# A change to a kernel

A Trainium2 kernel in Tile for eight cores. Each change is traced through the code before it is run; then its result is given, and at the end why.

## The inputs

From the reference program:

~~~python
D_MODEL = 1024
BATCH = 1
SEQ = 256
DEPTH = 4
GRID_W = 64
CTX_LEN = 256
N_MIXERS = 3
N_MLA_LAYERS = (DEPTH + 2) // 3
N_NA_LAYERS = (DEPTH + 1) // 3
N_SWA_LAYERS = DEPTH // 3
D_FF = -(-8 * D_MODEL // (3 * 256)) * 256
NORM_EPS = 1e-6
ROPE_THETA = 10000.0
NEG_INF = -1e30
Q_BLOCK = 128
MLA_HEADS = D_MODEL // 128
MLA_Q_LORA = D_MODEL // 4
MLA_KV_LORA = D_MODEL // 4
MLA_NOPE = 128
MLA_ROPE = 64
MLA_V = 128
NA_HEADS = D_MODEL // 64
NA_HEAD_DIM = 64
NA_WIN_ROWS = 8
NA_WIN_COLS = 16
SWA_HEADS = D_MODEL // 64
SWA_KV_HEADS = SWA_HEADS // 8
SWA_HEAD_DIM = 64
SWA_WINDOW = 128
SWA_BLOCK = 128
kernel_name = "hybrid_mla_na_swa_dit_trunk"
_drawn_inputs = setup_float32
def setup_float32(seed: int = 0) -> dict:
    key = jax.random.key(0)
    keys = iter(jax.random.split(key, 32))
    D = D_MODEL
    def normal(shape, std=1.0):
        return jax.random.normal(next(keys), shape, jnp.float32) * std
    def weight(shape, fan_in, gain=1.0):
        return normal(shape, gain * fan_in ** -0.5)
    def norm_gain(shape):
        return 1.0 + normal(shape, 0.05)
    return {
        "x": normal((BATCH, SEQ, D)),
        "c": normal((BATCH, D)),
        "ctx": normal((BATCH, CTX_LEN, D)),
        "c_ctx": normal((D,)),
        "w_mod": weight((DEPTH, D, 6 * D), D, 0.5),
        "b_mod": normal((DEPTH, 6 * D), 0.02),
        "g_pre_mix": norm_gain((DEPTH, D)),
        "g_post_mix": norm_gain((DEPTH, D)),
        "g_pre_ffn": norm_gain((DEPTH, D)),
        "g_post_ffn": norm_gain((DEPTH, D)),
        "w_ffn_in": weight((DEPTH, D, 2 * D_FF), D),
        "w_ffn_out": weight((DEPTH, D_FF, D), D_FF),
        "mla_w_in": weight((N_MLA_LAYERS, D, MLA_Q_LORA + MLA_KV_LORA + MLA_ROPE), D),
        "mla_g_q": norm_gain((N_MLA_LAYERS, MLA_Q_LORA)),
        "mla_w_uq": weight((N_MLA_LAYERS, MLA_Q_LORA, MLA_HEADS * (MLA_NOPE + MLA_ROPE)), MLA_Q_LORA),
        "mla_g_kv": norm_gain((N_MLA_LAYERS, MLA_KV_LORA)),
        "mla_w_ukv": weight((N_MLA_LAYERS, MLA_KV_LORA, MLA_HEADS * (MLA_NOPE + MLA_V)), MLA_KV_LORA),
        "mla_w_o": weight((N_MLA_LAYERS, MLA_HEADS * MLA_V, D), MLA_HEADS * MLA_V),
        "na_w_qkv": weight((N_NA_LAYERS, D, 3 * NA_HEADS * NA_HEAD_DIM), D),
        "na_rpb": normal((N_NA_LAYERS, NA_HEADS, 2 * NA_WIN_ROWS - 1, 2 * NA_WIN_COLS - 1), 0.1),
        "na_w_o": weight((N_NA_LAYERS, NA_HEADS * NA_HEAD_DIM, D), NA_HEADS * NA_HEAD_DIM),
        "swa_w_qkv": weight((N_SWA_LAYERS, D, (SWA_HEADS + 2 * SWA_KV_HEADS) * SWA_HEAD_DIM), D),
        "swa_sink": normal((N_SWA_LAYERS, SWA_HEADS), 0.5),
        "swa_w_o": weight((N_SWA_LAYERS, SWA_HEADS * SWA_HEAD_DIM, D), SWA_HEADS * SWA_HEAD_DIM),
    }
def setup_float32(seed=0):
    import zlib
    import numpy as np
    out = dict(_drawn_inputs(seed))
    spreads = {}
    factors = {'mla_g_q': 6.902, 'na_rpb': 8.0, 'swa_sink': 24.796}
    for name, (base, spread) in spreads.items():
        noise = np.random.default_rng([zlib.crc32(name.encode()), seed]).standard_normal(out[name].shape)
        drawn = base * np.exp(spread * noise) if base else spread * noise
        out[name] = jnp.asarray(drawn.astype(out[name].dtype))
    for name, factor in factors.items():
        out[name] = (out[name] * factor).astype(out[name].dtype)
    return out
def setup_inputs():
    return {k: jnp.asarray(v).astype(jnp.bfloat16) for k, v in setup_float32(0).items()}
~~~

## The kernel

This version passes the check below. Parts that the changes do not touch are left out, as marked.

~~~python
import numpy as np
import ml_dtypes
import concourse.bass as bass
import concourse.tile as tile
from concourse import mybir
BF = mybir.dt.bfloat16
F32 = mybir.dt.float32
AF = mybir.ActivationFunctionType
OP = mybir.AluOpType
AX = mybir.AxisListType
GROUP = [list(range(8))]
ALL = ("core_a", "core_b", "hbm")
EPS = 1e-6
NEG = -1e30
T = 32
FF = 352
def input_shard_spec():
    return {
        "x": (None, ALL, None),
        "ctx": (None, ALL, None),
        "w_ffn_out": (None, ALL, None),
        "mla_w_uq": (None, None, ALL),
# ... lines 23 to 37 left out
    ident = np.eye(128)
# ... lines 39 to 48 left out
    nam = np.where((kc[None, :] >= cs[:, None]) & (kc[None, :] < cs[:, None] + 16), 0.0, NEG)
# ... lines 50 to 58 left out
def kernel(tc, ins, outs):
# ... lines 60 to 64 left out
    pid = nc.sync.partition_id()
# ... lines 66 to 68 left out
    with ExitStack() as es:
# ... lines 70 to 77 left out
        def dma(out, in_, depth=2):
            d = nc.sync.dma_start(out=out, in_=in_)
            if len(paced) >= depth:
                tc.add_manual_dep(
                    d.ins,
                    paced[-depth].ins.name,
                    mybir.DependencyInfo(mybir.DependencyClass.Sync, mybir.DependencyReason.DATA),
                    reason="pace",
                )
            paced.append(d)
        qdma = nc.scalar.dma_start
        def c_tile(shape, dt, name):
            return cst.tile(shape, dt, name=name, tag=name)
        def a_tile(shape, dt, tag, bufs=None):
            if bufs is None:
                return act.tile(shape, dt, name=tag, tag=tag)
            return act.tile(shape, dt, name=tag, tag=tag, bufs=bufs)
        def bank(dt=F32):
            return big.tile([128, 512] if dt == F32 else [128, 1024], dt, name="bank", tag="bank")
        small = c_tile([48, 128], BF, "small")
        qdma(out=small[0:8, :], in_=ins["c"][:, :].rearrange("o (k p) -> (o k) p", p=128))
        qdma(out=small[8:16, :], in_=ins["c_ctx"][:].rearrange("(k p) -> k p", p=128))
        tf = c_tile([128, 256], BF, "tf")
        qdma(out=tf[:], in_=first_d[:, :])
        xin = c_tile([64, 1024], BF, "xin")
        qdma(out=xin[32:64, :], in_=ins["ctx"][0, :, :])
        qdma(out=xin[0:32, :], in_=ins["x"][0, :, :])
        graw = c_tile([128, 128], BF, "graw")
        for a, nm in enumerate(["g_pre_mix", "g_post_mix", "g_pre_ffn", "g_post_ffn"]):
            qdma(out=graw[a * 32 : a * 32 + 32, :], in_=ins[nm][:, :].rearrange("l (k p) -> (l k) p", p=128))
        qdma(out=small[40:44, :], in_=ins["mla_g_q"][:, :].rearrange("l (m p) -> (l m) p", p=128))
        qdma(out=small[44:48, :], in_=ins["mla_g_kv"][:, :].rearrange("l (m p) -> (l m) p", p=128))
        ident, ones = tf[:, 0:128], tf[:, 128:256]
        wm0 = wmp.tile([128, 8, 2, 128], BF, name="wmod", tag="wmod")
        src0 = ins["w_mod"][0, :, :].rearrange("(k p) n -> p k n", p=128)
        for m in range(2):
            dma(out=wm0[:, :, m, :], in_=src0[:, :, bass.ds(pid * 128 + m * 1024, 128)], depth=6)
        dma(out=small[16:18, :], in_=ins["b_mod"][0, 0:2048].rearrange("(m n) -> m n", m=2)[:, bass.ds(pid * 128, 128)], depth=6)
        dma(out=small[18:22, :], in_=ins["b_mod"][0, 2048:6144].rearrange("(r m p) -> r m p", m=4, p=128)[bass.ds(pid, 1), :, :].rearrange("r m p -> (r m) p"), depth=6)
        for l in range(1, 4):
            dma(out=small[16 + l * 6 : 22 + l * 6, :], in_=ins["b_mod"][l, :].rearrange("(r m p) -> r m p", m=6, p=128)[bass.ds(pid, 1), :, :].rearrange("r m p -> (r m) p"), depth=6)
        wmod = {}
        def load_wmod(i):
            src = ins["w_mod"][i, :, :].rearrange("(k p) n -> p k n", p=128)
            wmod[i] = []
            base, wid = (2048, 256) if i == 0 else (0, 384)
            for h in range(2):
                w = wmp.tile([128, 8, wid], BF, name="wmod", tag="wmod")
                for kk in range(2):
                    dma(
                        out=w[:, kk * 4 : kk * 4 + 4, :],
                        in_=src[:, kk * 4 : kk * 4 + 4, bass.ds(pid * (2 * wid) + base + h * wid, wid)],
                        depth=4 if i == 0 else 2,
                    )
                wmod[i].append(w)
        tr = c_tile([128, 1344], BF, "tr")
        cs_own = c_tile([128, 2, T], BF, "cs_own")
        mla = []
        def load_mla(j):
            d = {}
            dp = 4 if j == 0 else 2
            d["win"] = wap.tile([128, 8, 576], BF, name="mwin", tag="mwin")
            wsrc = ins["mla_w_in"][j, :, :].rearrange("(k p) n -> p k n", p=128)
            for kk in range(4):
                dma(out=d["win"][:, kk * 2 : kk * 2 + 2, :], in_=wsrc[:, kk * 2 : kk * 2 + 2, :], depth=dp)
            if j == 0:
                dma(out=tr[:], in_=rest_d[:, :], depth=dp)
                dma(out=cs_own[:], in_=cspe_d[:, :].rearrange("p (s n) -> p s n", s=2)[:, :, bass.ds(pid * T, T)], depth=dp)
            d["uq"] = wap.tile([128, 2, 256], BF, name="muq", tag="muq")
            dma(out=d["uq"][:, :, 0:192], in_=ins["mla_w_uq"][j, :, :].rearrange("(k p) n -> p k n", p=128), depth=dp)
            d["ukv"] = wap.tile([128, 2, 256], BF, name="mukv", tag="mukv")
            dma(out=d["ukv"][:], in_=ins["mla_w_ukv"][j, :, :].rearrange("(k p) n -> p k n", p=128), depth=dp)
            d["wo"] = wap.tile([128, 1024], BF, name="mwo", tag="mwo")
            dma(out=d["wo"][:], in_=ins["mla_w_o"][j, :, :], depth=dp)
            d["wpe"] = wap.tile([128, 8, 128], BF, name="mwpe", tag="mwpe")
            mla.append(d)
        def derive_mla(j):
            d = mla[j]
            e = nc.gpsimd if j else nc.vector
            e.tensor_copy(d["wpe"][:, :, 0:64], d["win"][:, :, 512:576])
            e.tensor_copy(d["wpe"][:, :, 64:96], d["win"][:, :, 544:576])
            e.tensor_copy(d["wpe"][:, :, 96:128], d["win"][:, :, 512:544])
            nc.gpsimd.tensor_copy(d["uq"][:, :, 192:224], d["uq"][:, :, 160:192])
            nc.gpsimd.tensor_copy(d["uq"][:, :, 224:256], d["uq"][:, :, 128:160])
        ffn = []
        def load_ffn(i):
            dp = 3 if i == 0 else 2
            w = wfp.tile([128, 8, 2, FF], BF, name="fin", tag="fin")
            src = ins["w_ffn_in"][i, :, :].rearrange("(k p) (g n) -> p k g n", p=128, g=2)
            for g in range(2):
                for kk in range(2):
                    dma(out=w[:, kk * 4 : kk * 4 + 4, g, :], in_=src[:, kk * 4 : kk * 4 + 4, g, bass.ds(pid * FF, FF)], depth=dp)
            wo = wfp.tile([128, 3, 1024], BF, name="fout", tag="fout")
            for kk in range(2):
                dma(out=wo[:, kk, :], in_=ins["w_ffn_out"][i, kk * 128 : kk * 128 + 128, :], depth=dp)
            dma(out=wo[0:96, 2, :], in_=ins["w_ffn_out"][i, 256:352, :], depth=dp)
            ffn.append((w, wo))
        load_mla(0)
        load_wmod(0)
# ... lines 177 to 181 left out
        m0, m1 = tr[:, 1024:1152], tr[:, 1152:1280]
        nam = tr[:, 1280:1344]
        csc = c_tile([128, 1], F32, "csc")
        nc.vector.memset(csc[0:64, :], 1.0)
        nc.vector.memset(csc[64:128, :], 0.0)
# ... lines 187 to 196 left out
        dma(out=nawo[:], in_=ins["na_w_o"][0, :, :])
        braw = c_tile([128, 2, 2, 256], BF, "braw")
        rpb = ins["na_rpb"]
        for h in range(2):
            for qr in range(4):
                src = bass.AP(rpb[:].tensor, h * 465 + (7 - qr) * 31 - 48, [[1, 64], [31, 4], [1, 64]])
                a = qr % 2
                dma(out=braw[a * 64 : a * 64 + 64, h, qr // 2, :].rearrange("p (r c) -> p r c", r=4), in_=src)
        load_ffn(1)
        load_wmod(2)
        sww = c_tile([128, 8, 4, 128], BF, "sww")
        swv = c_tile([128, 8, 64], BF, "swv")
        ssrc = ins["swa_w_qkv"][0, :, :].rearrange("(k p) n -> p k n", p=128)
        dma(out=sww[:, :, 0, :], in_=ssrc[:, :, bass.ds(pid * 128, 128)])
        dma(out=sww[:, :, 2, 0:64], in_=ssrc[:, :, bass.ds(kv * 64 + 1024, 64)])
        dma(out=swv[:], in_=ssrc[:, :, bass.ds(kv * 64 + 1152, 64)])
        swo = c_tile([128, 1024], BF, "swo")
        dma(out=swo[:], in_=ins["swa_w_o"][0, :, :])
        sinkr = c_tile([128, 2], BF, "sinkr")
        dma(out=sinkr[:], in_=ins["swa_sink"][:, :].partition_broadcast(128) if False else bass.AP(ins["swa_sink"][:].tensor, 0, [[0, 128], [1, 2]]))
        load_ffn(2)
        load_wmod(3)
        load_mla(1)
        load_ffn(3)
        bias = c_tile([128, 2, 2, 256], BF, "bias")
        sinkp = c_tile([128, 2], F32, "sinkp")
        nsink = c_tile([128, 2], F32, "nsink")
        def derive_na():
            for h in range(2):
                for qt in range(2):
                    nc.gpsimd.tensor_scalar(out=bias[:, h, qt, :], in0=braw[:, h, qt, :], scalar1=8.0, scalar2=None, op0=OP.mult)
                    nc.gpsimd.tensor_tensor(
                        out=bias[:, h, qt, :].rearrange("p (r c) -> p r c", r=4),
                        in0=bias[:, h, qt, :].rearrange("p (r c) -> p r c", r=4),
                        in1=nam.unsqueeze(1).broadcast_to([128, 4, 64]),
                        op=OP.add,
                    )
        def derive_swa():
            qv = sww[:, :, 0, :].rearrange("p k (h s d) -> p k h s d", h=2, s=2)
            qs = sww[:, :, 1, :].rearrange("p k (h s d) -> p k h s d", h=2, s=2)
            for s in range(2):
                for h in range(2):
                    nc.gpsimd.tensor_copy(qs[:, :, h, s, :], qv[:, :, h, 1 - s, :])
            nc.gpsimd.tensor_copy(sww[:, :, 2, 64:128], sww[:, :, 2, 0:64])
            for h in range(2):
                for s in range(2):
                    nc.gpsimd.tensor_copy(
                        sww[:, :, 3, h * 64 + s * 32 : h * 64 + s * 32 + 32], sww[:, :, 2, (1 - s) * 32 : (1 - s) * 32 + 32]
                    )
            nc.gpsimd.tensor_copy(sinkp[:], sinkr[:])
            nc.gpsimd.tensor_scalar(out=nsink[:], in0=sinkr[:], scalar1=-1.0, scalar2=None, op0=OP.mult)
        ps = bank(BF)
        nc.tensor.transpose(ps[:, 0:48], small[:, :], ident[0:48, 0:48])
        smT = c_tile([128, 48], F32, "smT")
        nc.vector.tensor_copy(smT[:], ps[:, 0:48])
        esc = c_tile([128, 16], F32, "esc")
        nc.scalar.activation(esc[:], smT[:, 0:16], AF.Exp, scale=-1.0)
        nc.vector.tensor_scalar(out=esc[:], in0=esc[:], scalar1=1.0, scalar2=None, op0=OP.add)
        nc.vector.reciprocal(esc[:], esc[:])
        sc = c_tile([128, 8, 2], BF, "sc")
        nc.vector.tensor_tensor(
            out=sc[:].rearrange("p k s -> p s k"),
            in0=esc[:].rearrange("p (s k) -> p s k", s=2),
            in1=smT[:, 0:16].rearrange("p (s k) -> p s k", s=2),
            op=OP.mult,
        )
        psx = bank(BF)
        for k in range(8):
            nc.tensor.transpose(psx[:, k * 64 : k * 64 + 64], xin[:, k * 128 : k * 128 + 128], ident[0:64, 0:64])
        res = {}
        for s, n in enumerate("xc"):
            res[n] = c_tile([128, 8, T], F32, f"res_{n}")
            nc.vector.tensor_copy(res[n][:], psx[:, 0:512].rearrange("p (k t) -> p k t", k=8)[:, :, s * 32 : s * 32 + 32])
        psg = bank(BF)
        nc.tensor.transpose(psg[:, 0:128], graw[:], ident)
        gT = c_tile([128, 4, 4, 8], F32, "gT")
        nc.vector.tensor_copy(gT[:].rearrange("p a l k -> p (a l k)"), psg[:, 0:128])
        vec = [None] * 4
        stb = stp.tile([128, 512], F32, name="st", tag="st")
        stx = {"x": stb[:, 0:256], "c": stb[:, 256:512]}
        idle = stp.tile([128, 512], F32, name="idle", tag="idle")
        def warm(us):
            for _ in range(int(us / 0.107)):
                nc.tensor.matmul(idle[:, 0:256], ident, tf[:, 0:256], start=True, stop=True)
        def mod_part(i, part, ws, cols, nm):
            ps = bank()[:, 0 : nm * 2]
            for m in range(nm):
                for k in range(8):
                    nc.tensor.matmul(ps[:, m * 2 : m * 2 + 2], ws(k, m), sc[:, k, :], start=k == 0, stop=k == 7)
            mt = a_tile([128, 6, 2], F32, "modtx")
            nc.vector.tensor_tensor(
                out=mt[:, 0:nm, :],
                in0=ps.rearrange("p (m s) -> p m s", s=2),
                in1=smT[:, cols : cols + nm].unsqueeze(2).broadcast_to([128, nm, 2]),
                op=OP.add,
            )
            M = c_tile([128, 8, nm * 2], F32, f"mods{i}{part}")
            with tc.collective(replica_groups=GROUP, shared_outs=[M[:]], sems=1, stream="m") as cc:
                (recv,) = cc.sems
                inc = cc.remote_dma_broadcast_einops(
                    M[:], mt[:, 0:nm, :].rearrange("p m s -> p (m s)"), remote_sem=recv, repeat="R p f -> S p R f"
                )
                cc.wait_inc(recv, inc, acquire=[M[:]])
            return M
        bc = lambda ap: ap.unsqueeze(2).broadcast_to([128, 8, T])
        def mod_vecs(i, mv, which):
            g = lambda a: gT[:, a, i, :].unsqueeze(2).broadcast_to([128, 8, 2])
            V = c_tile([128, len(which), 8, 2], F32, f"vec{i}{which}")
            d = vec[i] if vec[i] is not None else {"x": {}, "c": {}}
            for q, w in enumerate(which):
                m, ga, nm = {"A": (1, 0, "Am"), "G": (2, 1, "Gm"), "F": (4, 2, "Af"), "H": (5, 3, "Gf")}[w]
                if w in "AF":
                    nc.vector.scalar_tensor_tensor(out=V[:, q], in0=mv(m), scalar=1.0, in1=g(ga), op0=OP.add, op1=OP.mult)
                else:
                    nc.vector.tensor_tensor(out=V[:, q], in0=mv(m), in1=g(ga), op=OP.mult)
                for s, n in enumerate("xc"):
                    d[n][nm] = bc(V[:, q, :, s])
            for w, m, nm in (("A", 0, "Bm"), ("F", 3, "Bf")):
                if w in which:
                    B = c_tile([128, 8, 2], BF, f"sh{i}{w}")
                    nc.vector.tensor_copy(B[:], mv(m))
                    for s, n in enumerate("xc"):
                        d[n][nm] = bc(B[:, :, s])
            vec[i] = d
        def mods0a():
            M = mod_part(0, "a", lambda k, m: wm0[:, k, m, :], 16, 2)
            mod_vecs(0, lambda m: M[:].rearrange("p r (m s) -> p m r s", s=2)[:, m], "A")
        def mods0b():
            M = mod_part(0, "b", lambda k, m: wmod[0][m // 2][:, k, m % 2 * 128 : m % 2 * 128 + 128], 18, 4)
            v = M[:].rearrange("p r (m s) -> p (r m) s", s=2).rearrange("p (j k) s -> p j k s", j=4)
            mod_vecs(0, lambda m: v[:, m - 2], "GFH")
        def mods(i):
            M = mod_part(i, "", lambda k, m: wmod[i][m // 3][:, k, m % 3 * 128 : m % 3 * 128 + 128], 16 + i * 6, 6)
            v = M[:].rearrange("p r (m s) -> p (r m) s", s=2).rearrange("p (j k) s -> p j k s", j=6)
            mod_vecs(i, lambda m: v[:, m], "AGFH")
        def rstd_of(n, sq, tag):
            q = stq[n] = 1 - stq.get(n, 0)
            st = stx[n][:, q * 32 : 32 + q * 32]
            for b in range(8):
                nc.tensor.matmul(st, ones, sq[:, b, :], start=b == 0, stop=b == 7)
            lr = a_tile([128, T], F32, f"l{tag}")
            r = a_tile([128, T], BF, tag)
            nc.scalar.activation(lr[:], st, AF.Ln, scale=1.0 / 1024.0, bias=epsb[:, 0:1])
            nc.scalar.activation(r[:], lr[:], AF.Exp, scale=-0.5)
            return r
        stq = {}
        def prenorm(n, A, B, first=False):
            sq = a_tile([128, 8, T], BF, f"sq_{n}")
            nc.scalar.activation(sq[:], res[n][:], AF.Square)
            y = a_tile([128, 8, T], BF, f"y_{n}")
            rb = lambda r: r[:].unsqueeze(1).broadcast_to([128, 8, T])
            if first:
                r = rstd_of(n, sq, f"r_{n}")
                nc.vector.tensor_tensor(out=y[:], in0=res[n][:], in1=rb(r), op=OP.mult)
                yield 0.3, 3.0
                yield "need", "mods0a"
                nc.vector.tensor_tensor(out=y[:], in0=y[:], in1=A(), op=OP.mult)
            else:
                nc.vector.tensor_tensor(out=y[:], in0=res[n][:], in1=A(), op=OP.mult)
                r = rstd_of(n, sq, f"r_{n}")
                nc.vector.tensor_tensor(out=y[:], in0=y[:], in1=rb(r), op=OP.mult)
            h = a_tile([128, 8, T], BF, f"h_{n}")
            nc.vector.tensor_tensor(out=h[:], in0=y[:], in1=B(), op=OP.add)
            return h
        def gather(n, src, f):
            ev = a_tile([128, 8, f], BF, f"ev_{n}", 1)
            with tc.collective(replica_groups=GROUP, shared_outs=[ev[:]], sems=1, stream=n) as cc:
                (recv,) = cc.sems
                inc = cc.remote_dma_broadcast_einops(ev[:], src, remote_sem=recv, repeat="R p f -> S p R f")
                cc.wait_inc(recv, inc, acquire=[ev[:]])
            return ev
        def exchange(n, tx):
            rx = a_tile([128, 8, 256], BF, f"rx_{n}", 1)
            with tc.collective(replica_groups=GROUP, shared_outs=[rx[:]], sems=1, stream=n) as cc:
                (recv,) = cc.sems
                inc = cc.remote_dma_broadcast_einops(rx[:], tx[:], remote_sem=recv, rearrange="R p S f -> S p R f")
                cc.wait_inc(recv, inc, acquire=[rx[:]])
            return rx
        def outproj(n, kt):
            tx = a_tile([128, 8, 256], BF, f"tx_{n}", 1)
            txv = tx[:].rearrange("p s (f t) -> p f s t", f=8)
            L = len(kt)
            groups = [(0, 1), (2, 3), (4, 5), (6,), (7,)]
            banks = [None] * 5
            def mm(g, ks, f):
                if banks[g] is None:
                    banks[g] = bank()
                fb = groups[g][f]
                for i in ks:
                    w, a = kt[i]
                    nc.tensor.matmul(
                        banks[g][:, f * 256 : f * 256 + 256], w[:, fb * 128 : fb * 128 + 128], a, start=i == 0, stop=i == L - 1
                    )
# ... lines 390 to 405 left out
            yield 0.1 * 4 * L, 2.4
            return rx
        def residual(n, rx, G):
            sq = a_tile([128, 8, T], BF, f"sq_{n}")
            t1 = a_tile([128, 8, T], BF, f"t1_{n}")
            o = [bank(), bank()]
            for u in range(2):
                for r in range(8):
                    nc.tensor.matmul(o[u][:, 0:128], ident, rx[:, r, u * 128 : u * 128 + 128], start=r == 0, stop=r == 7)
            for u in range(2):
                fs = slice(u * 4, u * 4 + 4)
                ov = o[u][:, 0:128].rearrange("p (f t) -> p f t", f=4)
                if u == 0:
                    nc.scalar.activation(sq[:, fs], ov, AF.Square)
                nc.vector.tensor_tensor(out=t1[:, fs], in0=ov, in1=G[:, fs], op=OP.mult)
                if u == 1:
                    nc.scalar.activation(sq[:, fs], ov, AF.Square)
            yield 0.85, 0.7
            r = rstd_of(n, sq, f"r_{n}")
            nc.vector.tensor_tensor(out=t1[:], in0=t1[:], in1=r[:].unsqueeze(1).broadcast_to([128, 8, T]), op=OP.mult)
            nc.vector.tensor_tensor(out=res[n][:], in0=res[n][:], in1=t1[:], op=OP.add)
            yield 0.25, 1.8
        def ffn_block(n, i, ev):
            w, wo = ffn[i]
            hv = ev[:].rearrange("p r (f t) -> p f r t", f=8)
            kt = []
            gs = [None] * 3
            pu = None
            for g, m in ((0, 0), (0, 1), (0, 2), (1, 0), (1, 1), (1, 2)):
                sz = 128 if m < 2 else 96
                ps = bank()[0:sz, 0:256]
                for k in range(8):
                    nc.tensor.matmul(ps, w[:, k, g, m * 128 : m * 128 + sz], hv[:, k], start=k == 0, stop=k == 7)
                if g == 0:
                    e = a_tile([128, 256], F32, f"e_{n}")
                    nc.scalar.activation(e[0:sz, :], ps, AF.Exp, scale=-1.0)
                    nc.vector.tensor_scalar(out=e[0:sz, :], in0=e[0:sz, :], scalar1=1e18, scalar2=1.0, op0=OP.min, op1=OP.add)
                    nc.scalar.activation(e[0:sz, :], e[0:sz, :], AF.Ln)
                    nc.scalar.activation(e[0:sz, :], e[0:sz, :], AF.Exp, scale=-1.0)
                    gt = a_tile([128, 256], BF, f"gs{m}_{n}", 1)
                    nc.vector.tensor_tensor(out=gt[0:sz, :], in0=ps, in1=e[0:sz, :], op=OP.mult)
                    gs[m] = gt
                else:
                    h = a_tile([128, 256], BF, f"hf{m}_{n}", 1)
                    nc.vector.tensor_tensor(out=h[0:sz, :], in0=ps, in1=gs[m][0:sz, :], op=OP.mult)
                    kt.append((wo[0:sz, m, :], h[0:sz, :]))
                yield 0.86, 0.0
            return (yield from outproj(n, kt))
        def softmax(n, S, nk, scale, sink=None):
# ... lines 455 to 461 left out
            P = a_tile([128, nk * 128], BF, f"P_{n}", 4)
# ... lines 463 to 471 left out
        smi = [0]
        def transP(P, nk, PT, qt, e):
            pt = bank(BF)
            for k in range(nk):
                nc.tensor.transpose(pt[:, k * 128 : k * 128 + 128], P[:, k * 128 : k * 128 + 128], ident)
            o, i_ = PT[:, 0:nk, qt * 128 : qt * 128 + 128], pt[:, 0 : nk * 128].rearrange("p (k q) -> p k q", k=nk)
            if e:
                nc.scalar.copy(o, i_)
            else:
                nc.vector.tensor_copy(o, i_)
        mk = {}
        def mla_lat(n, j, h):
            d = mla[j]
            si = "xc".index(n)
            pv = bank()[:, 0 : 5 * T].rearrange("p (m t) -> p m t", m=5)
            for m in range(5):
                for k in range(8):
                    w = d["win"][:, k, m * 128 : m * 128 + 128] if m < 4 else d["wpe"][:, k, :]
                    nc.tensor.matmul(pv[:, m, :], w, h[:, k, :], start=k == 0, stop=k == 7)
            sq = a_tile([128, 4, T], BF, f"sl_{n}")
            nc.scalar.activation(sq[:], pv[:, 0:4, :], AF.Square)
            pe = a_tile([128, T], BF, f"pe_{n}")
            nc.vector.tensor_tensor(out=pe[:], in0=pv[:, 4, :], in1=cs_own[:, si, :], op=OP.mult)
            t2 = a_tile([128, 4, T], BF, f"t2_{n}")
            for a in range(2):
                gq = smT[:, 40 + a * 4 + j * 2 : 42 + a * 4 + j * 2].unsqueeze(2).broadcast_to([128, 2, T])
                nc.vector.tensor_tensor(out=t2[:, a * 2 : a * 2 + 2, :], in0=pv[:, a * 2 : a * 2 + 2, :], in1=gq, op=OP.mult)
            yield 1.1, 0.4
            st = stx[n][:, 64:128].rearrange("p (a t) -> p a t", a=2)
            for a in range(2):
                for b in range(2):
                    nc.tensor.matmul(st[:, a, :], ones, sq[:, a * 2 + b, :], start=b == 0, stop=b == 1)
            r = a_tile([128, 2, T], F32, f"rl_{n}")
            nc.scalar.activation(r[:], st, AF.Ln, scale=1.0 / 256.0, bias=epsb[:, 0:1])
            nc.scalar.activation(r[:], r[:], AF.Exp, scale=-0.5)
            tl = a_tile([128, 5, T], BF, f"tl_{n}")
            pd = stx[n][:, 128:160]
            nc.tensor.matmul(pd, pdup, pe[:], start=True, stop=True)
            nc.vector.tensor_copy(tl[:, 4, :], pd)
            for a in range(2):
                nc.vector.tensor_tensor(
                    out=tl[:, a * 2 : a * 2 + 2, :],
                    in0=t2[:, a * 2 : a * 2 + 2, :],
                    in1=r[:, a, :].unsqueeze(1).broadcast_to([128, 2, T]),
                    op=OP.mult,
                )
            ev = gather(n, tl[:].rearrange("p m t -> p (m t)"), 5 * T)
            yield 0.2, 3.0
            return ev
        def mla_kv(n, j, ev):
            d = mla[j]
            L = ev[:].rearrange("p r (m t) -> p m r t", m=5)
# ... lines 524 to 545 left out
        def mla_attn(n, j, ev):
            d = mla[j]
            L = ev[:].rearrange("p r (m t) -> p m r t", m=5)
            ps = bank()
            for k in range(2):
                nc.tensor.matmul(ps[:, 0:256], d["uq"][:, k, 0:128], L[:, k], start=k == 0, stop=k == 1)
            ps2 = bank()
            for k in range(2):
                nc.tensor.matmul(ps2[:, 0:256], d["uq"][:, k, 128:256], L[:, k], start=k == 0, stop=k == 1)
# ... lines 555 to 570 left out
            PT = a_tile([128, nk, 256], BF, f"PT0_{n}", 1)
            Ps = []
            for qt in range(2):
                S = bank()
# ... lines 575 to 591 left out
        def heads2(n, qT, kvs, vd, wo, extra=None, sinks=False):
# ... lines 593 to 595 left out
            for h in range(2):
                hp = slice(h * 64, h * 64 + 64)
                for qt in range(2):
                    S = bank()
# ... lines 600 to 609 left out
            for h in range(2):
                hp = slice(h * 64, h * 64 + 64)
                PT = a_tile([128, nk, 256], BF, f"PT{h}_{n}", 1)
# ... lines 613 to 615 left out
                for k in range(nk):
                    V = kvs[k // 2][1]
# ... lines 618 to 623 left out
        def proj(hv, w):
            ps = bank()
            for k in range(8):
                nc.tensor.matmul(ps[:, 0:256], w(k), hv[:, k], start=k == 0, stop=k == 7)
            return ps
        def flat(n, ev):
            hc = a_tile([128, 8, 256], BF, "hc", 1)
            src = ev[:].rearrange("p r (f t) -> p f r t", f=8)
            for q in range(2):
                nc.vector.tensor_copy(hc[:, q * 4 : q * 4 + 4, :].rearrange("p f (r t) -> p f r t", r=8), src[:, q * 4 : q * 4 + 4])
            return hc
        def vproj(n, hc, w, vd):
            ps = bank()
            V = a_tile([128, 2, vd], BF, f"V_{n}", 1)
            for tt in range(2):
                for k in range(8):
                    nc.tensor.matmul(
                        ps[:, tt * vd : tt * vd + vd], hc[:, k, tt * 128 : tt * 128 + 128], w(k), start=k == 0, stop=k == 7
                    )
            nc.scalar.copy(V[:].rearrange("p t v -> p (t v)"), ps[:, 0 : 2 * vd])
            return V
        def na_block(n, ev):
# ... lines 646 to 657 left out
            V = vproj(n, hc, lambda k: naw[:, k, 2, :], 128)
# ... lines 659 to 669 left out
        def swa_block(n, ev):
# ... lines 671 to 691 left out
            V = vproj(n, hc, lambda k: swv[:, k, :], 64)
# ... lines 693 to 695 left out
            if n == "x":
                yield "need", ("kv", "c", 2)
                kvs = [swk["c"], swk["x"]]
                def extra(i, h, qt):
                    if i == 0:
                        return [(0, 256, None)]
                    if qt == 0:
                        return [(0, 128, None), (128, 256, (ident, m0))]
                    return [(0, 128, (ident, m1)), (128, 256, None)]
            else:
                kvs, extra = [swk["c"]], None
            return (yield from heads2(n, qk[0], kvs, 64, swo, extra, sinks=True))
        events = {}
        def mix_in(n, i):
            yield "need", ("mods", i)
            h = yield from prenorm(n, lambda: vec[i][n]["Am"], lambda: vec[i][n]["Bm"], first=i == 0)
            if i in (0, 3):
                yield 0.25, 1.5
                return (yield from mla_lat(n, i // 3, h))
            ev = gather(n, h[:].rearrange("p f t -> p (f t)"), 256)
            yield 0.25, 3.9
            return ev
        def mix(n, i, ev):
            if i in (0, 3):
                return mla_attn(n, i // 3, ev)
            return na_block(n, ev) if i == 1 else swa_block(n, ev)
        def layer(n, i, ev):
            rx = yield from mix(n, i, ev)
            yield "need", ("gates", i)
            yield from residual(n, rx, vec[i][n]["Gm"])
            h = yield from prenorm(n, lambda: vec[i][n]["Af"], lambda: vec[i][n]["Bf"])
            ev = gather(n, h[:].rearrange("p f t -> p (f t)"), 256)
            yield 0.25, 3.9
            rx = yield from ffn_block(n, i, ev)
            yield from residual(n, rx, vec[i][n]["Gf"])
        def stream(n):
            for i in range(4):
                ev = yield from mix_in(n, i)
                if n == "c" and i == 3:
                    yield from mla_kv(n, 1, ev)
                    events[("kv", n, 3)] = 0
                    return
                yield from layer(n, i, ev)
        def side():
            derive_mla(0)
            mods0a()
            events["mods0a"] = events[("mods", 0)] = 0
            yield 0.5, 6.0
            mods0b()
            events[("gates", 0)] = 0
            yield 0.8, 25.0
            for i in range(1, 4):
                mods(i)
                events[("mods", i)] = events[("gates", i)] = 0
                if i == 1:
                    derive_na()
                elif i == 2:
                    derive_swa()
                else:
                    derive_mla(1)
                yield 1.5, 45.0
        def merge(gens, order):
            clock = 0.0
            ready = {n: 0.0 for n in gens}
            block = {n: None for n in gens}
            while gens:
                for n in gens:
                    if block[n] is not None and block[n] in events:
                        ready[n] = max(ready[n], events[block[n]])
                        block[n] = None
                live = [n for n in order if n in gens and block[n] is None]
                now = [n for n in live if ready[n] <= clock]
                n = now[0] if now else min(live, key=lambda q: ready[q])
                if ready[n] - clock > 0.4 and clock > 3.0:
                    warm((ready[n] - clock) * 0.7)
                clock = max(clock, ready[n])
                try:
                    a, b = next(gens[n])
                except StopIteration:
                    del gens[n]
                    continue
                if a == "need":
                    block[n] = b
                    continue
                clock += a
                ready[n] = clock + b
                for k in events:
                    if events[k] == 0:
                        events[k] = clock
# ... lines 785 to 799 left out
~~~

## The check

Each version is built for the chip and then run in the instruction-level simulator with its race detector on. The run must end, and the outputs must be finite and agree with the reference within bounds. A version can fail by a data race, a semaphore race, a deadlock, NaN or inf, wrong values, a read of memory that it has not written, or a refusal by the build. The simulator fills memory that was never written with NaN and refuses most reads of bytes that still belong to an earlier tile. Tile gives a tile its slot at its first write; tiles of one tag take their slots in the order in which the code first writes them, while other ready work may be reordered; a deadlock over slots is found when the kernel is built.

## Change 1, to the kernel above

~~~diff
--- before.py
+++ after.py
@@ -94,28 +94,31 @@
             return act.tile(shape, dt, name=tag, tag=tag, bufs=bufs)
         def bank(dt=F32):
             return big.tile([128, 512] if dt == F32 else [128, 1024], dt, name="bank", tag="bank")
-        small = c_tile([48, 128], BF, "small")
-        qdma(out=small[0:8, :], in_=ins["c"][:, :].rearrange("o (k p) -> (o k) p", p=128))
-        qdma(out=small[8:16, :], in_=ins["c_ctx"][:].rearrange("(k p) -> k p", p=128))
+        sm1 = c_tile([50, 128], BF, "sm1")
+        sm2 = c_tile([126, 128], BF, "sm2")
+        rows = lambda nm: ins[nm][:, :].rearrange("l (k p) -> (l k) p", p=128)
+        qdma(out=sm1[0:8, :], in_=rows("c"))
+        qdma(out=sm1[8:16, :], in_=ins["c_ctx"][:].rearrange("(k p) -> k p", p=128))
         tf = c_tile([128, 256], BF, "tf")
         qdma(out=tf[:], in_=first_d[:, :])
-        xin = c_tile([64, 1024], BF, "xin")
-        qdma(out=xin[32:64, :], in_=ins["ctx"][0, :, :])
-        qdma(out=xin[0:32, :], in_=ins["x"][0, :, :])
-        graw = c_tile([128, 128], BF, "graw")
-        for a, nm in enumerate(["g_pre_mix", "g_post_mix", "g_pre_ffn", "g_post_ffn"]):
-            qdma(out=graw[a * 32 : a * 32 + 32, :], in_=ins[nm][:, :].rearrange("l (k p) -> (l k) p", p=128))
-        qdma(out=small[40:44, :], in_=ins["mla_g_q"][:, :].rearrange("l (m p) -> (l m) p", p=128))
-        qdma(out=small[44:48, :], in_=ins["mla_g_kv"][:, :].rearrange("l (m p) -> (l m) p", p=128))
+        dma(out=sm1[16:18, :], in_=ins["b_mod"][0, 0:2048].rearrange("(m n) -> m n", m=2)[:, bass.ds(pid * 128, 128)], depth=8)
+        xin = {"c": c_tile([32, 1024], BF, "xin_c"), "x": c_tile([32, 1024], BF, "xin_x")}
+        qdma(out=xin["c"][:], in_=ins["ctx"][0, :, :])
+        qdma(out=sm1[18:50, :], in_=rows("g_pre_mix"))
+        qdma(out=xin["x"][:], in_=ins["x"][0, :, :])
+        for a, nm in enumerate(["mla_g_q", "mla_g_kv"]):
+            qdma(out=sm2[22 + a * 4 : 26 + a * 4, :], in_=rows(nm))
+        for a, nm in enumerate(["g_post_mix", "g_pre_ffn", "g_post_ffn"]):
+            qdma(out=sm2[30 + a * 32 : 62 + a * 32, :], in_=rows(nm))
         ident, ones = tf[:, 0:128], tf[:, 128:256]
         wm0 = wmp.tile([128, 8, 2, 128], BF, name="wmod", tag="wmod")
         src0 = ins["w_mod"][0, :, :].rearrange("(k p) n -> p k n", p=128)
         for m in range(2):
-            dma(out=wm0[:, :, m, :], in_=src0[:, :, bass.ds(pid * 128 + m * 1024, 128)], depth=6)
-        dma(out=small[16:18, :], in_=ins["b_mod"][0, 0:2048].rearrange("(m n) -> m n", m=2)[:, bass.ds(pid * 128, 128)], depth=6)
-        dma(out=small[18:22, :], in_=ins["b_mod"][0, 2048:6144].rearrange("(r m p) -> r m p", m=4, p=128)[bass.ds(pid, 1), :, :].rearrange("r m p -> (r m) p"), depth=6)
-        for l in range(1, 4):
-            dma(out=small[16 + l * 6 : 22 + l * 6, :], in_=ins["b_mod"][l, :].rearrange("(r m p) -> r m p", m=6, p=128)[bass.ds(pid, 1), :, :].rearrange("r m p -> (r m) p"), depth=6)
+            dma(out=wm0[:, :, m, :], in_=src0[:, :, bass.ds(pid * 128 + m * 1024, 128)], depth=8)
+        def load_bias():
+            dma(out=sm2[0:4, :], in_=ins["b_mod"][0, 2048:6144].rearrange("(r m p) -> r m p", m=4, p=128)[bass.ds(pid, 1), :, :].rearrange("r m p -> (r m) p"), depth=8)
+            for l in range(1, 4):
+                dma(out=sm2[l * 6 - 2 : l * 6 + 4, :], in_=ins["b_mod"][l, :].rearrange("(r m p) -> r m p", m=6, p=128)[bass.ds(pid, 1), :, :].rearrange("r m p -> (r m) p"), depth=8)
         wmod = {}
         def load_wmod(i):
             src = ins["w_mod"][i, :, :].rearrange("(k p) n -> p k n", p=128)
@@ -139,8 +142,9 @@
             d["win"] = wap.tile([128, 8, 576], BF, name="mwin", tag="mwin")
             wsrc = ins["mla_w_in"][j, :, :].rearrange("(k p) n -> p k n", p=128)
             for kk in range(4):
-                dma(out=d["win"][:, kk * 2 : kk * 2 + 2, :], in_=wsrc[:, kk * 2 : kk * 2 + 2, :], depth=dp)
+                dma(out=d["win"][:, kk * 2 : kk * 2 + 2, :], in_=wsrc[:, kk * 2 : kk * 2 + 2, :], depth=8 if j == 0 else dp)
             if j == 0:
+                load_bias()
                 dma(out=tr[:], in_=rest_d[:, :], depth=dp)
                 dma(out=cs_own[:], in_=cspe_d[:, :].rearrange("p (s n) -> p s n", s=2)[:, :, bass.ds(pid * T, T)], depth=dp)
             d["uq"] = wap.tile([128, 2, 256], BF, name="muq", tag="muq")
@@ -153,12 +157,14 @@
             mla.append(d)
         def derive_mla(j):
             d = mla[j]
-            e = nc.gpsimd if j else nc.vector
+            e = nc.vector
             e.tensor_copy(d["wpe"][:, :, 0:64], d["win"][:, :, 512:576])
             e.tensor_copy(d["wpe"][:, :, 64:96], d["win"][:, :, 544:576])
             e.tensor_copy(d["wpe"][:, :, 96:128], d["win"][:, :, 512:544])
-            nc.gpsimd.tensor_copy(d["uq"][:, :, 192:224], d["uq"][:, :, 160:192])
-            nc.gpsimd.tensor_copy(d["uq"][:, :, 224:256], d["uq"][:, :, 128:160])
+        def derive_uq(j):
+            d = mla[j]
+            nc.vector.tensor_copy(d["uq"][:, :, 192:224], d["uq"][:, :, 160:192])
+            nc.vector.tensor_copy(d["uq"][:, :, 224:256], d["uq"][:, :, 128:160])
         ffn = []
         def load_ffn(i):
             dp = 3 if i == 0 else 2
@@ -224,53 +230,54 @@
         def derive_na():
             for h in range(2):
                 for qt in range(2):
-                    nc.gpsimd.tensor_scalar(out=bias[:, h, qt, :], in0=braw[:, h, qt, :], scalar1=8.0, scalar2=None, op0=OP.mult)
-                    nc.gpsimd.tensor_tensor(
-                        out=bias[:, h, qt, :].rearrange("p (r c) -> p r c", r=4),
-                        in0=bias[:, h, qt, :].rearrange("p (r c) -> p r c", r=4),
-                        in1=nam.unsqueeze(1).broadcast_to([128, 4, 64]),
-                        op=OP.add,
+                    v = lambda t: t[:, h, qt, :].rearrange("p (r c) -> p r c", r=4)
+                    nc.vector.scalar_tensor_tensor(
+                        out=v(bias), in0=v(braw), scalar=8.0, in1=nam.unsqueeze(1).broadcast_to([128, 4, 64]), op0=OP.mult, op1=OP.add
                     )
         def derive_swa():
             qv = sww[:, :, 0, :].rearrange("p k (h s d) -> p k h s d", h=2, s=2)
             qs = sww[:, :, 1, :].rearrange("p k (h s d) -> p k h s d", h=2, s=2)
             for s in range(2):
                 for h in range(2):
-                    nc.gpsimd.tensor_copy(qs[:, :, h, s, :], qv[:, :, h, 1 - s, :])
-            nc.gpsimd.tensor_copy(sww[:, :, 2, 64:128], sww[:, :, 2, 0:64])
+                    nc.vector.tensor_copy(qs[:, :, h, s, :], qv[:, :, h, 1 - s, :])
+            nc.vector.tensor_copy(sww[:, :, 2, 64:128], sww[:, :, 2, 0:64])
             for h in range(2):
                 for s in range(2):
-                    nc.gpsimd.tensor_copy(
+                    nc.vector.tensor_copy(
                         sww[:, :, 3, h * 64 + s * 32 : h * 64 + s * 32 + 32], sww[:, :, 2, (1 - s) * 32 : (1 - s) * 32 + 32]
                     )
-            nc.gpsimd.tensor_copy(sinkp[:], sinkr[:])
-            nc.gpsimd.tensor_scalar(out=nsink[:], in0=sinkr[:], scalar1=-1.0, scalar2=None, op0=OP.mult)
+            nc.vector.tensor_copy(sinkp[:], sinkr[:])
+            nc.vector.tensor_scalar(out=nsink[:], in0=sinkr[:], scalar1=-1.0, scalar2=None, op0=OP.mult)
         ps = bank(BF)
-        nc.tensor.transpose(ps[:, 0:48], small[:, :], ident[0:48, 0:48])
-        smT = c_tile([128, 48], F32, "smT")
-        nc.vector.tensor_copy(smT[:], ps[:, 0:48])
+        nc.tensor.transpose(ps[:, 0:50], sm1[:, :], ident[0:50, 0:50])
+        smT1 = c_tile([128, 50], F32, "smT1")
+        nc.vector.tensor_copy(smT1[:], ps[:, 0:50])
         esc = c_tile([128, 16], F32, "esc")
-        nc.scalar.activation(esc[:], smT[:, 0:16], AF.Exp, scale=-1.0)
-        nc.vector.tensor_scalar(out=esc[:], in0=esc[:], scalar1=1.0, scalar2=None, op0=OP.add)
+        nc.scalar.activation(esc[:], smT1[:, 0:16], AF.Exp, scale=-1.0)
+        nc.vector.tensor_scalar(out=esc[:], in0=esc[:], scalar1=1e18, scalar2=1.0, op0=OP.min, op1=OP.add)
         nc.vector.reciprocal(esc[:], esc[:])
         sc = c_tile([128, 8, 2], BF, "sc")
         nc.vector.tensor_tensor(
             out=sc[:].rearrange("p k s -> p s k"),
             in0=esc[:].rearrange("p (s k) -> p s k", s=2),
-            in1=smT[:, 0:16].rearrange("p (s k) -> p s k", s=2),
+            in1=smT1[:, 0:16].rearrange("p (s k) -> p s k", s=2),
             op=OP.mult,
         )
-        psx = bank(BF)
-        for k in range(8):
-            nc.tensor.transpose(psx[:, k * 64 : k * 64 + 64], xin[:, k * 128 : k * 128 + 128], ident[0:64, 0:64])
         res = {}
-        for s, n in enumerate("xc"):
+        for n in "cx":
+            psx = bank(BF)
+            for k in range(8):
+                nc.tensor.transpose(psx[:, k * 32 : k * 32 + 32], xin[n][:, k * 128 : k * 128 + 128], ident[0:32, 0:32])
             res[n] = c_tile([128, 8, T], F32, f"res_{n}")
-            nc.vector.tensor_copy(res[n][:], psx[:, 0:512].rearrange("p (k t) -> p k t", k=8)[:, :, s * 32 : s * 32 + 32])
-        psg = bank(BF)
-        nc.tensor.transpose(psg[:, 0:128], graw[:], ident)
-        gT = c_tile([128, 4, 4, 8], F32, "gT")
-        nc.vector.tensor_copy(gT[:].rearrange("p a l k -> p (a l k)"), psg[:, 0:128])
+            nc.vector.tensor_copy(res[n][:].rearrange("p k t -> p (k t)"), psx[:, 0:256])
+        smT2 = c_tile([128, 126], F32, "smT2")
+        def small2():
+            ps = bank(BF)
+            nc.tensor.transpose(ps[:, 0:126], sm2[:, :], ident[0:126, 0:126])
+            nc.vector.tensor_copy(smT2[:], ps[:, 0:126])
+        def gain(a, i):
+            c0 = 18 if a == 0 else 30 + (a - 1) * 32
+            return (smT1 if a == 0 else smT2)[:, c0 + i * 8 : c0 + i * 8 + 8]
         vec = [None] * 4
         stb = stp.tile([128, 512], F32, name="st", tag="st")
         stx = {"x": stb[:, 0:256], "c": stb[:, 256:512]}
@@ -278,7 +285,7 @@
         def warm(us):
             for _ in range(int(us / 0.107)):
                 nc.tensor.matmul(idle[:, 0:256], ident, tf[:, 0:256], start=True, stop=True)
-        def mod_part(i, part, ws, cols, nm):
+        def mod_part(i, part, ws, bsrc, cols, nm):
             ps = bank()[:, 0 : nm * 2]
             for m in range(nm):
                 for k in range(8):
@@ -287,7 +294,7 @@
             nc.vector.tensor_tensor(
                 out=mt[:, 0:nm, :],
                 in0=ps.rearrange("p (m s) -> p m s", s=2),
-                in1=smT[:, cols : cols + nm].unsqueeze(2).broadcast_to([128, nm, 2]),
+                in1=bsrc[:, cols : cols + nm].unsqueeze(2).broadcast_to([128, nm, 2]),
                 op=OP.add,
             )
             M = c_tile([128, 8, nm * 2], F32, f"mods{i}{part}")
@@ -300,7 +307,7 @@
             return M
         bc = lambda ap: ap.unsqueeze(2).broadcast_to([128, 8, T])
         def mod_vecs(i, mv, which):
-            g = lambda a: gT[:, a, i, :].unsqueeze(2).broadcast_to([128, 8, 2])
+            g = lambda a: gain(a, i).unsqueeze(2).broadcast_to([128, 8, 2])
             V = c_tile([128, len(which), 8, 2], F32, f"vec{i}{which}")
             d = vec[i] if vec[i] is not None else {"x": {}, "c": {}}
             for q, w in enumerate(which):
@@ -319,14 +326,14 @@
                         d[n][nm] = bc(B[:, :, s])
             vec[i] = d
         def mods0a():
-            M = mod_part(0, "a", lambda k, m: wm0[:, k, m, :], 16, 2)
+            M = mod_part(0, "a", lambda k, m: wm0[:, k, m, :], smT1, 16, 2)
             mod_vecs(0, lambda m: M[:].rearrange("p r (m s) -> p m r s", s=2)[:, m], "A")
         def mods0b():
-            M = mod_part(0, "b", lambda k, m: wmod[0][m // 2][:, k, m % 2 * 128 : m % 2 * 128 + 128], 18, 4)
+            M = mod_part(0, "b", lambda k, m: wmod[0][m // 2][:, k, m % 2 * 128 : m % 2 * 128 + 128], smT2, 0, 4)
             v = M[:].rearrange("p r (m s) -> p (r m) s", s=2).rearrange("p (j k) s -> p j k s", j=4)
             mod_vecs(0, lambda m: v[:, m - 2], "GFH")
         def mods(i):
-            M = mod_part(i, "", lambda k, m: wmod[i][m // 3][:, k, m % 3 * 128 : m % 3 * 128 + 128], 16 + i * 6, 6)
+            M = mod_part(i, "", lambda k, m: wmod[i][m // 3][:, k, m % 3 * 128 : m % 3 * 128 + 128], smT2, i * 6 - 2, 6)
             v = M[:].rearrange("p r (m s) -> p (r m) s", s=2).rearrange("p (j k) s -> p j k s", j=6)
             mod_vecs(i, lambda m: v[:, m], "AGFH")
         def rstd_of(n, sq, tag):
@@ -423,7 +430,7 @@
             yield 0.85, 0.7
             r = rstd_of(n, sq, f"r_{n}")
             nc.vector.tensor_tensor(out=t1[:], in0=t1[:], in1=r[:].unsqueeze(1).broadcast_to([128, 8, T]), op=OP.mult)
-            nc.vector.tensor_tensor(out=res[n][:], in0=res[n][:], in1=t1[:], op=OP.add)
+            mark[0] = nc.vector.tensor_tensor(out=res[n][:], in0=res[n][:], in1=t1[:], op=OP.add)
             yield 0.25, 1.8
         def ffn_block(n, i, ev):
             w, wo = ffn[i]
@@ -494,7 +501,7 @@
             nc.vector.tensor_tensor(out=pe[:], in0=pv[:, 4, :], in1=cs_own[:, si, :], op=OP.mult)
             t2 = a_tile([128, 4, T], BF, f"t2_{n}")
             for a in range(2):
-                gq = smT[:, 40 + a * 4 + j * 2 : 42 + a * 4 + j * 2].unsqueeze(2).broadcast_to([128, 2, T])
+                gq = smT2[:, 22 + a * 4 + j * 2 : 24 + a * 4 + j * 2].unsqueeze(2).broadcast_to([128, 2, T])
                 nc.vector.tensor_tensor(out=t2[:, a * 2 : a * 2 + 2, :], in0=pv[:, a * 2 : a * 2 + 2, :], in1=gq, op=OP.mult)
             yield 1.1, 0.4
             st = stx[n][:, 64:128].rearrange("p (a t) -> p a t", a=2)
@@ -726,6 +733,8 @@
             h = yield from prenorm(n, lambda: vec[i][n]["Af"], lambda: vec[i][n]["Bf"])
             ev = gather(n, h[:].rearrange("p f t -> p (f t)"), 256)
             yield 0.25, 3.9
+            if n == "c":
+                events[("ffn", i)] = 0
             rx = yield from ffn_block(n, i, ev)
             yield from residual(n, rx, vec[i][n]["Gf"])
         def stream(n):
@@ -736,24 +745,32 @@
                     events[("kv", n, 3)] = 0
                     return
                 yield from layer(n, i, ev)
+        mark = [None]
         def side():
-            derive_mla(0)
             mods0a()
             events["mods0a"] = events[("mods", 0)] = 0
-            yield 0.5, 6.0
+            derive_mla(0)
+            yield 0.5, 7.0
+            small2()
+            derive_uq(0)
+            yield 0.1, 5.0
             mods0b()
             events[("gates", 0)] = 0
-            yield 0.8, 25.0
+            yield 0.8, 1.0
             for i in range(1, 4):
+                yield "need", ("ffn", i - 1)
+                yield 0.0, 3.0
                 mods(i)
                 events[("mods", i)] = events[("gates", i)] = 0
-                if i == 1:
-                    derive_na()
-                elif i == 2:
-                    derive_swa()
-                else:
-                    derive_mla(1)
-                yield 1.5, 45.0
+                with tc.issue_after(mark[0].ins):
+                    if i == 1:
+                        derive_na()
+                    elif i == 2:
+                        derive_swa()
+                    else:
+                        derive_mla(1)
+                        derive_uq(1)
+                yield 1.5, 0.0
         def merge(gens, order):
             clock = 0.0
             ready = {n: 0.0 for n in gens}
~~~

### Trace

1. Hunks in order.
 - Loads: `small`, `xin` and `graw` become `sm1` [50,128], `sm2` [126,128] and `xin["c"]`/`xin["x"]` [32,1024]; `load_bias` is new.
 - `load_mla(0)`: depth 8 for `win`, and it calls `load_bias()`.
 - `derive_mla` moves to VectorE, and its two `uq` copies go to `derive_uq`.
 - `derive_na`/`derive_swa` move to VectorE, with one fused `scalar_tensor_tensor`.
 - Transposes: `smT1` [128,50] at once, `smT2` [128,126] inside `small2()`, `res` built per stream, `gain` replacing `gT`.
 - `mod_part` gains `bsrc`; `mods0a` reads `smT1`, `mods0b`/`mods` read `smT2`.
 - `residual` stores `mark[0]`.
 - `mla_lat` reads `gq` from `smT2[:, 22 + ...]`.
 - `layer` sets `("ffn", i)`.
 - `side` is reordered, calls `small2()`, and has new waits and `issue_after`.

2. Are all rows of `sm1` and `sm2` loaded? `sm1`: 0:8 c, 8:16 c_ctx, 16:18 b_mod, 18:50 g_pre_mix (4 layers × 8), total 50. `sm2`: 0:4 from layer 0; `l * 6 - 2` gives 4:10, 10:16, 16:22; 22:26 and 26:30 for the two MLA gains (2 layers × 2 rows each); then 30:62, 62:94, 94:126. Total 126, no gap.

3. Do the column indices match? `mods(i)` uses `i * 6 - 2`, giving 4, 10, 16. `mods0b` uses 0. `gq` for a=1, j=1 is 22+4+2 = 28 to 30. `gain(3,3)` is 30+64+24 = 118 to 126. `gain(0,3)` is 18+24 = 42 to 50 of `smT1`. All agree.

4. Transposes. `ps[:, 0:50]` and `ps[:, 0:126]` in bf16 are 100 and 252 bytes, inside one 2 KiB bank, with even counts at unit step, so every pair of two-byte slots fills an aligned word, as the Trainium skill's PSUM page asks. `psx` covers k*32 to 256 columns, all written by eight transposes before the copy. `xin[n]` starts at partition 0 with `ident[0:32, 0:32]`. This closes.

5. VectorE operands. `scalar_tensor_tensor` computes `braw*8 + nam` with both tensor inputs in SBUF starting at partition 0, so they share a start quadrant. The `derive_swa` copies are single-input SBUF copies. `esc` now has min 1e18 before the add, which keeps it finite. No complaint here.

6. `mark[0].ins`: is it None at first use? The side's loop for i=1 stops at `yield "need", ("ffn", 0)`. That event is set in `layer("c", 0)` after `yield from residual(...)`, which assigns `mark[0]`. So it is set. The derived instructions are on VectorE, the engine of the marked add. Does the wait chain lock up? Stream c reaches ("ffn", i-1) from mods of layer i-1 alone (in layer 2, x needs `("kv","c",2)` from c, not the reverse on the printed lines). No cycle in the generator order.

7. Who writes `smT2` before the first read? The only writer is `nc.vector.tensor_copy(smT2[:], ps[:, 0:126])` in `small2()`, and the only call is in `side`, after `yield 0.5, 7.0`. Readers are `mods0b`, `mods`, `gain` for a≥1, and `gq` in `mla_lat`. `mods0a` uses "A" only, so `gain(0,0)` reads `smT1`: closed. `mods0b` follows `small2()` in the same generator: closed. `gq` sits in another generator, so `merge` has to be run by hand.

8. `merge`, clock 0. Each stream starts with `yield "need", ("mods", 0)` and blocks whatever `order` is. The side runs `mods0a()`, sets both events to 0, runs `derive_mla(0)`, and yields 0.5, 7.0: clock 0.5, side ready 7.5, events stamped 0.5.
 - Streams unblock with ready 0.5. The first runs `prenorm` with `first=True` and yields 0.3, 3.0: clock 0.8, ready 3.8. The second: clock 1.1, ready 4.1.
 - The smallest ready is 3.8; clock 3.8. That stream yields `"need", "mods0a"`, which is already present, so the next pass clears it. It finishes `h` and `mix_in` yields 0.25, 1.5: clock 4.05, ready 5.55.
 - The second at 4.1 likewise: clock 4.35, ready 5.85.
 - The smallest ready is now 5.55 against the side's 7.5. The first stream resumes into `mla_lat`.

9. That segment of `mla_lat` runs from its start to `yield 1.1, 0.4`. It contains `gq = smT2[:, 22 + a * 4 + j * 2 : 24 + ...]` and the `t2` `tensor_tensor` reading `gq`. So this instruction is emitted at clock 5.55. The clock becomes 6.65, and the second stream, ready 5.85, emits its own `gq` reads before the clock reaches 7.75. Only then is the side, ready 7.5, eligible, and only then is `small2()` traced.

10. Can scheduling rescue it? Tile draws dependencies from the order in which the code accesses a tile. The read of `smT2` comes first with no earlier writer, so nothing makes it wait for `small2`; the later copy becomes a write after that read. The tile has no slot until its first write. Could the lines left out after `merge` change this? No printed line calls `small2` elsewhere, and swapping `order` between streams only swaps which one reads first: both read by 7.5. In the old code `smT` was written in the prologue, so the same read was safe there; moving the gains to `smT2` removed that.

11. Is `derive_uq(0)` late in the same way? Its readers are in `mla_attn`, entered after `gather` and `yield 0.2, 3.0`, so after about 10.9; the side runs at about 7.75. That closes. `wpe` is written by `derive_mla(0)` in the side's first segment, before any `mla_lat`. That closes too.

12. Weighing. One fault is certain from the printed clock arithmetic: both streams' layer-0 `mla_lat` read `smT2` before any code has written it. The loads, indices and waits otherwise check out. The forecast is a read of never-written memory, whether refused while the tile has no bytes or met as the NaN fill; NaN is the second way it could be labelled.

Verdict before the run: it reads memory that it has not written, or goes out of bounds (chance of passing: 6 in 100).

### Result

The version read memory that it had not written, or went out of bounds.

~~~text
concourse.bass_interp.WorkerFailure: Worker process crashed during simulation: 1 (exit code 1), 2 (exit code 1), 3 (exit code 1), 4 (exit code 1), 5 (exit code 1), 6 (exit code 1), 7 (exit code 1), 8 (exit code 1)
Worker 1 raised RuntimeError: Attempt to read data for sbuf tensor smT2_297 (id: 57) accessed memory that's uninitialized
(The other workers' errors are in this exception's `raised`, and on stderr.)
~~~

## Trying a fix

Steps 7 to 9 already found it: the uninitialized SBUF tensor `smT2_297` is `smT2`, read through `gq` at clocks 5.55 and 5.85, while `small2()` is traced only at 7.5. The `mla_lat` streams need an event set after that write; a wait keeps the late transpose and does not rest on clock estimates.

~~~diff
--- before.py
+++ after.py
@@ -500,4 +500,5 @@
             pe = a_tile([128, T], BF, f"pe_{n}")
             nc.vector.tensor_tensor(out=pe[:], in0=pv[:, 4, :], in1=cs_own[:, si, :], op=OP.mult)
+            yield "need", "small2"
             t2 = a_tile([128, 4, T], BF, f"t2_{n}")
             for a in range(2):
@@ -754,4 +755,5 @@
             small2()
             derive_uq(0)
+            events["small2"] = 0
             yield 0.1, 5.0
             mods0b()
~~~

Both streams now stop before `gq`, the side is the one live generator and runs `small2()` at 7.5, and the event releases them at 7.6. At layer 3 the event is already present. Two `pv` banks stay held while `small2` takes a third; that should fit. `derive_uq(0)` is also ordered before `mla_attn`. The remaining risk is a fault that the crash hid, such as a slot deadlock or a wrong value under the new ordering of `side`. Chance of passing: 85 in 100.

The patched version passed the check.

The patched version was run in the simulator only, not on a chip. The patch cures the fault: the multiply that reads `gq` is traced after `small2()`. It gives up tracing the streams' `t2` work ahead of `small2()` and `derive_uq(0)`. Calling `small2()` before `side`'s first yield was another place. In the cause, "at clocks 5.55 and 5.85" is wrong for the second: 5.85 is its ready time and the read is traced at 6.65. Nor is `small2()` traced at 7.5, which is the side's ready time: it follows at 7.75, or at 7.95 if the `order` in the left-out lines puts the first stream, ready at 7.05, ahead of the side. That three banks fit rests partly on left-out lines.

## Why change 1 failed

The rule comes from the code and Tile's tracing order: a read with no earlier writer waits for no write, and the later copy only becomes a write after that read.

Before the change, `smT` was written in the prologue. A chip would compute from wrong data too (not run): the code leaves the multiply ahead of the copy, so it would use leftover SBUF bytes as gains.

The trace in hindsight. The forecast was right, by the right cause. Steps 8 and 9 decided it, and a recount of `merge` agrees with them. Step 7 rightly singled out `gq` as the reader outside `side`.

Step 12 left open whether a refused read or the NaN fill would come first; the result shows the refusal. Step 6 covered the unseen parts of the generators only as far as printed lines go. No second fault was named, and none showed in the patched version, where `derive_uq(0)` is traced before the event that lets the streams go on towards `mla_attn`.

To carry over. When a change moves a tile's first write out of a prologue into one of several interleaved generators, check that the write is traced before the first read in each other generator. An event that each reader waits for settles it; where there is none, run the modelled clock by hand and compare the two moments.
